# Token-mixing gated layer, then forget-gated attention, for prefill and decode

A Trainium2 kernel in raw Bass, and a series of changes to it. Each change is traced through the code, then its result is given.

The kernel streams weight units of 128 output columns through two slots of `raw`. For each unit ScalarE writes a high part with `hi` or `hi_scaled`, VectorE writes the remainder with `lo` or `lo_scaled`, and TensorE adds three products per block in `three`. The counts `raw_in0`/`raw_in1`, `hi_ready`, `lo_ready`, `hl_used` and `mm` carry a slot from DMA to split to matmul and back to DMA. A gated layer (units 0 to 63) and a layer norm come first, then a forget gate, then eight attention phases that each handle two heads while the next phase's projections run between them, then output and decode steps. Every engine runs its own program, and named semaphores order them.

## The inputs

The reference program's inputs, by name, type and shape:

~~~text
x_prompt: float32 [1, 1024, 1024]
x_sample: float32 [8, 1, 1024]
c_prompt: float32 [1, 1024]
c_sample: float32 [8, 1024]
cache_k: float32 [40, 128, 16, 64]
cache_v: float32 [40, 128, 16, 64]
cache_logf: float32 [40, 128, 16]
page_table: int32 [8, 4]
w_ada: float32 [2, 1024, 3072]
b_ada: float32 [2, 3072]
ln_g: float32 [2, 1024]
ln_b: float32 [2, 1024]
cm_w_in: float32 [1, 1024, 6144]
cm_b_in: float32 [1, 6144]
cm_ln_v_g: float32 [1, 2048]
cm_ln_v_b: float32 [1, 2048]
cm_w_s: float32 [1, 8, 128, 128]
cm_b_s: float32 [1, 8, 128]
cm_w_out: float32 [1, 2048, 1024]
cm_b_out: float32 [1, 1024]
kv_w: float32 [1024, 2064]
kv_b: float32 [2064]
fa_w_in: float32 [1, 1024, 2048]
fa_b_in: float32 [1, 2048]
fa_w_out: float32 [1, 1024, 1024]
fa_b_out: float32 [1, 1024]
~~~

## The kernel

This version passes the check below. Parts that the changes do not touch are left out, as marked.

~~~python
from contextlib import ExitStack
import concourse.bass as bass
from concourse import mybir
F32 = mybir.dt.float32
F32R = mybir.dt.float32r
BF16 = mybir.dt.bfloat16
I32 = mybir.dt.int32
ACT = mybir.ActivationFunctionType
ALU = mybir.AluOpType
AX = mybir.AxisListType
P = 128
D = 1024
KB = D // P
T = 1024
TT = T // P
NS = 8
TA = T + NS
TH = TA // 3
W = 2 * D
WB = W // P
H = 16
HD = 64
NP = 4
PAST = NP * P
HALF = 512
ALPHA = 4.0 ** 0.25
EPS = 1e-5
SCALE = HD ** -0.5
MASKED = -1e30
U_V, U_ZU, U_OUT, U_F, U_B, U_FA = 0, WB, 3 * WB, 4 * WB, 4 * WB + 1, 4 * WB + 1 + 4 * KB
U_FS = U_FA + KB
N_UNITS = U_FS
COLS = {}
# ... lines 34 to 38 left out
N_COLS = _n
def wait(eng, sem, value):
    if isinstance(value, int) and value <= 0:
        return
    eng.wait_ge(sem, value)
def settle(eng, sem):
    eng.sem_inc(sem, 1)
def trunk(nc, units, w_ada, c_t, x_t, cols_d, ws_t, bs_row, ln_rows, table, cache_k, cache_v, cache_f,
          y_out, ys_out, k_out, v_out, f_out, kqv_s_out, vn_out):
    ctx = ExitStack()
    with ctx:
        sems = {}
        def S(name):
            if name not in sems:
                sems[name] = ctx.enter_context(nc.semaphore(name))
            return sems[name]
        BASE = 16512
        R1 = BASE
        R2 = R1 + 2 * KB * TA * 4
        RW = R2 + WB * TA * 4
        R3 = RW + 6 * 4096
        RC = R3 + 45216
        def at(name, shape, dt, offset):
            return nc.alloc_sbuf_tensor_at(name, shape, dt, offset=offset)
# ... lines 63 to 78 left out
        V = at("V", [P, WB, TT, P], F32, R2 + 512)
# ... lines 80 to 186 left out
        def col(name, i=None):
            a, n = COLS[name]
            return cols[:, a:a + n] if i is None else cols[:, a + i:a + i + 1]
        def col_at(name, i):
            a, _ = COLS[name]
            return cols[:, bass.ds(a + i, 1)] if not isinstance(i, int) else col(name, i)
        def wide(ap, n):
            return ap.rearrange("p (a o) -> p a o", o=1).broadcast_to([ap.shape[0], ap.shape[1], n])
        def over(ap, n):
            return ap.rearrange("p (o b) -> p o b", o=1).broadcast_to([ap.shape[0], n, ap.shape[1]])
        ps = [ctx.enter_context(nc.psum_tensor(f"bank{i}{i + 1}", [P, 2, 512], F32)) for i in (0, 2, 4, 6)]
        def bank(b):
            return ps[b // 2][:, b % 2, :]
        SUMS = {1: 3, 2: 7, 3: 7}
        def pair(n):
            return ps[n][:, :, :].rearrange("p a b -> p (a b)")
        def third(s, t):
            return bank(3 * s + t)[:, 0:TH]
        def thirds(eng_op, s, sb, *rest):
            for t in range(3):
                last = eng_op(t, third(s, t), sb[:, t * TH:(t + 1) * TH], *rest)
            return last
        scr_x = nc.dram_tensor("scr_x", [KB, P, T], F32, kind="Internal").ap()
        scr_c = nc.dram_tensor("scr_c", [H, T], F32, kind="Internal").ap()
        scr_q = nc.dram_tensor("scr_q", [NS, D], F32, kind="Internal").ap()
        block = ctx.enter_context(nc.Block())
        @block.sync
        def _(sp):
            sp.dma_start(cT[:, :, :], c_t).then_inc(S("c_in"), 16)
            sp.dma_start(cols[:, :], cols_d).then_inc(S("cols_in"), 16)
            for a in (8, 0):
                for i in range(4):
# ... lines 219 to 225 left out
            def load(u, slot, i=None):
                wait(sp, S("lo_ready"), u - 1)
                sp.dma_start(raw[:, slot, :, :], units[u, :, :, :]).then_inc(S(f"raw_in{slot}"), 16)
# ... lines 229 to 254 left out
                sp.dma_start(xb[:, b % 2, :], x_t[:, b, 0:T]).then_inc(S(f"xb_in{b % 2}"), 16)
            load(U_F, 0)
            def load_b(m, s):
                wait(sp, S("mm"), 3 * m - 5)
                if isinstance(m, int) and m == 1:
                    sp.wait_ge(S("f_mm"), 1)
                settle(sp, S("settled"))
                load(U_B + m, s)
            for m in range(4):
                load_b(m, (m + 1) % 2)
            with sp.Fori(1, KB) as j:
                for q in range(4):
                    load_b(4 * j + q, (q + 1) % 2)
# ... lines 268 to 292 left out
            for b in range(KB):
                u = U_FS + b
                wait(sp, S("lo_ready"), U_FS)
                wait(sp, S("fs_used"), b - 1)
                sp.dma_start(raw[:, u % 2, :, :], units[U_FA + b, :, :, :]).then_inc(S(f"raw_in{u % 2}"), 16)
            for t in range(TT):
                sp.wait_ge(S("yo_ready"), t + 1)
# ... lines 300 to 306 left out
        def _(pool):
# ... lines 308 to 345 left out
            for t in range(TT):
                pool.wait_ge(S("x1f_ready"), t + 1)
                pool.dma_start(scr_x[:, :, t * P:(t + 1) * P].rearrange("k p t -> p k t"), x1f[:, t % 2, :, :])\
                    .then_inc(S(f"scr_x_out{t % 2}"), 16)
            pool.wait_ge(S("f_ready"), 1)
            pool.dma_start(f_out, fp[:, :]).then_inc(S("f_out"), 16)
            pool.wait_ge(S("c_ready"), 1)
            pool.dma_start(scr_c, fc[:, :]).then_inc(S("scr_c"), 16)
            pool.wait_ge(S("scr_c"), 16)
            def load_c(j, h):
                pool.dma_start(ckb[:, h, :], scr_c[bass.ds(2 * j + h, 1), :].broadcast_to([P, T])
                               if not isinstance(j, int) else scr_c[2 * j + h:2 * j + h + 1, :].broadcast_to([P, T]))\
                    .then_inc(S(f"ckb_in{h}"), 16)
            def store_kv(j, par):
                pool.wait_ge(S("evac"), 12 * j + 3)
                wait(pool, S("k_out"), 16 * j)
                g.tensor_tensor(kf[:, :], kq_hi[:, par, 0, :].bitcast(F32), kq_lo[:, par, 0, :].bitcast(F32), ALU.add)\
                    .then_inc(S("kf_ready"), 1)
                pool.wait_ge(S("kf_ready"), j + 1)
                pool.dma_start(k_out[j, :, :], kf[:, :]).then_inc(S("k_out"), 16)
                pool.wait_ge(S("evac"), 12 * j + 9)
                settle(pool, S("settled"))
                pool.dma_start(v_out[j, :, :], vT[:, :]).then_inc(S("v_out"), 16)
            pool.wait_ge(S("f_out"), 16)
            load_c(0, 0)
            load_c(0, 1)
            store_kv(0, 0)
            def phase(j, par):
                store_kv(j + 1, 1 - par)
                for h in range(2):
                    pool.wait_ge(S("nl_ready"), 16 * j + 15 + h)
                    load_c(j + 1, h)
            phase(0, 0)
            with pool.Fori(0, KB // 2 - 1) as i2:
                phase(2 * i2 + 1, 1)
                phase(2 * i2 + 2, 0)
            pool.wait_ge(S("evac"), 12 * KB)
            pool.dma_start(kqv_s_out, kqvzS[:, 0:3, :, :]).then_inc(S("kqv_s_out"), 16)
            pool.wait_ge(S("table_in"), 16)
            pool.wait_ge(S("lo_ready"), U_B + 4 * KB)
            pool.wait_ge(S("mm"), 12 * KB)
            pool.wait_ge(S("pv_done"), 16 * KB)
# ... lines 388 to 409 left out
        def _(act):
            A = nc.scalar.activation
            def hi(u, slot, n, free="hl_used", value=None):
                act.wait_ge(S(f"raw_in{slot}"), 16 * n)
                wait(act, S(free), u - 1 if value is None else value)
                A(w_hi[:, slot, :, :], raw[:, slot, :, :], ACT.Copy).then_inc(S("hi_ready"), 1)
            def hi_scaled(u, slot, n, free, value):
                act.wait_ge(S(f"raw_in{slot}"), 16 * n)
                wait(act, S(free), value)
                for k in range(KB):
                    last = A(w_hi[:, slot, k, :], raw[:, slot, k, :], ACT.Copy, scale=one_p[:, k:k + 1])
                last.then_inc(S("hi_ready"), 1)
            act.wait_ge(S("c_in"), 16)
            A(thc[:, :, :], cT[:, :, :], ACT.Tanh, scale=0.5).then_inc(S("thc"), 1)
            act.wait_ge(S("hs_ready"), 1)
            A(h_hi[:, :, T:TA], hsf[:, :, :], ACT.Copy).then_inc(S("hs_hi"), 1)
            hi(0, 0, 1)
            for k in range(KB):
                act.wait_ge(S("hf_ready"), k + 1)
                A(h_hi[:, k, 0:T], tmps[k % 2][:, 0:T], ACT.Copy).then_inc(S("h_hi_ready"), 1)
            def gelu_v(j, s):
                act.wait_ge(S("hl_used"), U_V + j + 1)
                wait(act, S("v_tr"), j - 1)
                wait(act, S("v_s"), j - 1)
                for t in range(3):
                    last = A(tmps[s][:, t * TH:(t + 1) * TH], third(s, t), ACT.Gelu_apprx_tanh,
                             bias=col_at("b_in", WB + j))
                last.then_inc(S("v_act"), 1)
            act.wait_ge(S("h_ready"), KB)
            for j in range(2):
                hi(j + 1, (j + 1) % 2, (j + 1) // 2 + 1)
# ... lines 441 to 447 left out
            def sqrt_s(n):
                act.wait_ge(S("s_var"), n)
                A(rsd[:, :], rsd[:, :], ACT.Sqrt).then_inc(S("s_sqrt"), 1)
            sqrt_s(1)
            def act_zu(j):
                hi(U_ZU + 2 * j + 1, 1, WB // 2 + j + 1)
                act.wait_ge(S("hl_used"), U_ZU + 2 * j + 1)
                wait(act, S("y_ready"), j)
                for t in range(3):
# ... lines 457 to 468 left out
            for k in range(WB):
                if k == 0:
                    act.wait_ge(S("y_ready"), WB)
                    act.wait_ge(S("ada_used"), 2 * WB)
                wait(act, S("y_lo_ready"), k - 1)
                A(y_tmp[:, k % 2, :], yT[:, k, :], ACT.Copy).then_inc(S("y_tmp_ready"), 1)
            for b in range(KB):
                for s in range(2):
                    u = U_OUT + 2 * b + s + 1
                    hi(u, u % 2, u // 2 + 1)
                if b == 0:
                    act.wait_ge(S("gate_ready"), 1)
                act.wait_ge(S("hl_used"), U_OUT + 2 * b + 2)
                wait(act, S("r_ready"), b)
                for t in range(3):
                    last = A(fg[:, t * TH:(t + 1) * TH], third(b % 2, t), ACT.Identity,
                             bias=gb[:, b:b + 1], scale=g1[:, b:b + 1])
                last.then_inc(S("fg_ready"), 1)
            def layer_norm_act(t, n0, dst, free):
                act.wait_ge(S("ln_var"), n0 + t + 1)
                A(lr[:, t % 2:t % 2 + 1], lr[:, t % 2:t % 2 + 1], ACT.Sqrt).then_inc(S("ln_sqrt"), 1)
                act.wait_ge(S("ln_stat"), n0 + t + 1)
                wait(act, S(free), t - 1)
                A(dst, pair(t % 2), ACT.Identity, bias=lnm[:, t % 2:t % 2 + 1], scale=lr[:, t % 2:t % 2 + 1])\
                    .then_inc(S("ln_hat"), 1)
            def x1_hi(t):
                act.wait_ge(S("x1f_ready"), t + 1)
                if t == 0:
                    act.wait_ge(S("hl_used"), U_OUT + 2 * KB)
                A(x_hi[:, :, t * P:(t + 1) * P], x1f[:, t % 2, :, :], ACT.Copy).then_inc(S("x1_hi"), 1)
            sqrt_s(2)
            for t in range(TT):
                layer_norm_act(t, 0, xhat[:, t % 2, :, :].rearrange("p a b -> p (a b)"), "ln1_back")
                if t >= 1:
                    x1_hi(t - 1)
            x1_hi(TT - 1)
            act.wait_ge(S("f_abs"), 1)
            A(fe[:, :], fe[:, :], ACT.Exp, scale=-1.0).then_inc(S("f_exp"), 1)
            act.wait_ge(S("f_exp"), 1)
            A(fe[:, :], fe[:, :], ACT.Ln, bias=1.0).then_inc(S("f_ln"), 1)
            def split_hi(j, q):
                u = U_B + 4 * j + q
                n = 2 * j + (U_B + q) // 2 + 1
                free = ("hl_used", u - 1) if isinstance(j, int) and 4 * j + q < 2 else ("mm", 12 * j + 3 * q - 3)
                (hi_scaled if q in (1, 3) else hi)(u, (U_B + q) % 2, n, *free)
            def evac_hi(j, q, half, par):
                act.wait_ge(S("mm"), 12 * j + 3 * q + half + 2)
                src = bank((q + half + 1) % 2)
                cs = slice(half * HALF, half * HALF + HALF)
                if q == 0:
                    wait(act, S("s_done"), 16 * j - 16)
                    wait(act, S("kf_ready"), j - 1)
                    settle(act, S("settled"))
                    A(kq_hi[:, par, 0, cs], src, ACT.Identity, bias=col_at("b_kqvz", j)).then_inc(S("ev_hi"), 1)
                elif q == 1:
                    act.wait_ge(S("evac"), 12 * j + 4)
                    settle(act, S("settled"))
                    A(kq_hi[:, par, 1, cs], src, ACT.Identity, bias=kqvzS[:, 1, j, 8:9]).then_inc(S("ev_hi"), 1)
                elif q == 3:
                    if half == 0:
                        act.wait_ge(S("hbz_ready"), j + 1)
                    wait(act, S("zs_done"), 2 * j + half)
                    A(zth[:, :], src, ACT.Tanh, bias=hbz2[:, 0:1], scale=0.5).then_inc(S("ev_hi"), 1)
            def v_hi(j):
                act.wait_ge(S("vt_done"), j + 1)
                wait(act, S("pv_done"), 16 * j)
                A(Vhl[:, :, :, 0, :], pair(2).rearrange("p (t h d) -> p t h d", t=TT, h=2), ACT.Copy)\
                    .then_inc(S("v_hi"), 1)
            def pt_high(j, i):
                nk = i // 2 + 1
                act.wait_ge(S("t_done"), 16 * j + i + 1)
                wait(act, S("pv_done"), 16 * j + i)
                A(pt_hi[:, 0:nk, :], pair(2)[:, 0:nk * P], ACT.Copy).then_inc(S("pt_hi"), 1)
# ... lines 542 to 547 left out
            def o_part(j, i):
                act.wait_ge(S("pv_done"), 16 * j + i + 1)
                act.wait_ge(S("rcp_ready"), 16 * j + i + 1)
                wait(act, S("o_evac"), 16 * j + i)
                A(otmp[:, :], bank(6 + i % 2)[:, HD:2 * HD], ACT.Copy, scale=rcp[:, i % 2:i % 2 + 1])\
                    .then_inc(S("otmp_ready"), 1)
            split_hi(0, 0)
            for q in range(4):
                split_hi((q + 1) // 4, (q + 1) % 4)
                if q != 2:
                    for half in range(2):
                        evac_hi(0, q, half, 0)
            act.wait_ge(S("f_out"), 16)
            v_hi(0)
            HALVES = {2: (0, 0), 5: (0, 1), 7: (1, 0), 10: (1, 1), 13: (2, 0), 15: (2, 1)}
            def phase(j, par, more):
                for i in range(16):
                    if i >= 1:
                        pt_high(j, i - 1)
                    exp(j, i)
                    if more and i in HALVES and HALVES[i][0] != 2:
                        evac_hi(j + 1, *HALVES[i], 1 - par)
                    if more and i in (0, 5, 10):
                        split_hi(j + 1, i // 5 + 1)
                    if i >= 1:
                        o_part(j, i - 1)
                pt_high(j, 15)
                o_part(j, 15)
                if more:
                    split_hi(j + 2, 0)
                    evac_hi(j + 1, 3, 0, 1 - par)
                    v_hi(j + 1)
                    evac_hi(j + 1, 3, 1, 1 - par)
            phase(0, 0, True)
            with act.Fori(0, KB // 2 - 1) as i2:
                phase(2 * i2 + 1, 1, True)
                phase(2 * i2 + 2, 0, True)
            phase(KB - 1, 1, False)
            act.wait_ge(S("y2_ready"), KB)
            act.wait_ge(S("s_done"), 16 * KB)
            act.wait_ge(S("kf_ready"), KB)
            for k in range(KB):
                A(y2_hi[:, k, :], y2T[:, k, :], ACT.Copy).then_inc(S("y2_hi"), 1)
            for b in range(KB):
# ... lines 592 to 612 left out
        def _(dve):
            v = nc.vector
            chain = [0]
            def link(ins):
                chain[0] += 1
                ins.then_inc(S("dve_chain"), 1)
                dve.wait_ge(S("dve_chain"), chain[0])
            def lo(u, slot):
                dve.wait_ge(S("hi_ready"), u + 1)
                v.tensor_tensor(w_lo[:, slot, :, :], raw[:, slot, :, :], w_hi[:, slot, :, :].bitcast(F32), ALU.subtract)\
                    .then_inc(S("lo_ready"), 1)
            def lo_scaled(u, slot):
                dve.wait_ge(S("hi_ready"), u + 1)
                for k in range(KB):
# ... lines 627 to 632 left out
            v.tensor_scalar(scT[:, :, :], scT[:, :, :], 0.5, None, ALU.mult).then_inc(S("sc_ready"), 1)
            dve.wait_ge(S("cols_in"), 16)
            v.tensor_scalar(hbz[:, :], cols[:, COLS["b_in"][0] + 2 * WB:COLS["b_in"][0] + 3 * WB], 0.5, None, ALU.mult)\
                .then_inc(S("hbz"), 1)
# ... lines 637 to 648 left out
            def h_low(k):
                dve.wait_ge(S("h_hi_ready"), k + 1)
                v.tensor_tensor(h_lo[:, k, 0:T], tmps[k % 2][:, 0:T], h_hi[:, k, 0:T].bitcast(F32), ALU.subtract)\
                    .then_inc(S("h_ready"), 1)
            for k in range(KB):
                wait(dve, S("h_ready"), k - 1)
                v.tensor_scalar(tmps[k % 2][:, 0:T], xT[:, k, 0:T], one_p[:, k:k + 1], mT[:, k, 8:9], ALU.mult, ALU.add)\
                    .then_inc(S("hf_ready"), 1)
                if k >= 1:
                    h_low(k - 1)
            h_low(KB - 1)
            dve.wait_ge(S("rs_mm"), 1)
            dve.wait_ge(S("bs_in"), 16)
            for j in range(WB):
                g = j // 2
                last = v.scalar_tensor_tensor(Cst[:, j, :], pair(3)[:, g * P:(g + 1) * P], col("v_b", j),
                                              bs_b[:, g, :], ALU.mult, ALU.add)
            last.then_inc(S("cst_ready"), 1)
            def store_v(j, s):
                dve.wait_ge(S("v_act"), j + 1)
                v.tensor_copy(vS[:, j, :], tmps[s][:, T:TA]).then_inc(S("v_s"), 1)
                dve.wait_ge(S("v_tr"), j + 1)
                v.tensor_copy(V[:, j, :, :], pair(3).rearrange("p (t c) -> p t c", c=P)).then_inc(S("v_stored"), 1)
            def stats(jq):
                dve.wait_ge(S("v_stored"), 4 * jq + 4)
                for t in range(TT):
                    last = v.bn_stats(vstat[:, t, jq, :], V[:, 4 * jq:4 * jq + 4, t, :])
                return last
            for j in range(WB):
                lo(j + 1, (j + 1) % 2)
                store_v(j, j % 2)
                if j % 4 == 3:
                    last = stats(j // 4)
            link(last)
            for t in range(TT):
                last = v.bn_aggr(mv[:, t, :], vstat[:, t, :, :].rearrange("p a b -> p (a b)"))
# ... lines 685 to 740 left out
            for k in range(WB):
                dve.wait_ge(S("y_tmp_ready"), k + 1)
                if k == 0:
                    dve.wait_ge(S("hl_used"), U_OUT)
                v.tensor_tensor(y_lo[:, k, :], yT[:, k, :], y_tmp[:, k % 2, :].bitcast(F32), ALU.subtract)\
                    .then_inc(S("y_lo_ready"), 1)
                dve.wait_ge(S("y_lo_ready"), k + 1)
                v.tensor_copy(y_hi[:, k, :], yT[:, k, :]).then_inc(S("y_split"), 1)
            def gates(layer, bname):
                a = 24 * layer + 16
                link(v.tensor_scalar(g1[:, :], mT[:, a:a + 8, 8], 1.0, None, ALU.add))
                v.tensor_scalar(gS[:, :, :], mT[:, a:a + 8, 0:NS], 1.0, None, ALU.add)
                link(v.tensor_tensor(gb[:, :], g1[:, :], col(bname), ALU.mult))
            dve.wait_ge(S("ada_ev"), WB)
            gates(0, "b_out")
            v.tensor_scalar(one_p[:, :], mT[:, 32:40, 8], 1.0, None, ALU.add).then_inc(S("gate_ready"), 1)
            for b in range(KB):
                for s in range(2):
                    u = U_OUT + 2 * b + s + 1
                    lo(u, u % 2)
                dve.wait_ge(S("fg_ready"), b + 1)
                dve.wait_ge(S(f"xb_in{b % 2}"), 16 * (b // 2 + 1))
                v.tensor_scalar(rS[:, b, :], bank(3 * (b % 2) + 2)[:, TH - NS:TH], col("b_out", b), None, ALU.add)
                v.scalar_tensor_tensor(rT[:, b, :], xb[:, b % 2, :], ALPHA, fg[:, 0:T], ALU.mult, ALU.add)\
                    .then_inc(S("r_ready"), 1)
            dve.wait_ge(S("r_ready"), KB)
            def residual_s(x):
                link(v.tensor_tensor(rS[:, :, :], rS[:, :, :], gS[:, :, :], ALU.mult))
                link(v.scalar_tensor_tensor(rS[:, :, :], x, ALPHA, rS[:, :, :], ALU.mult, ALU.add))
# ... lines 770 to 776 left out
            def layer_norm_stats(t, n0):
                dve.wait_ge(S("ln_tr"), n0 + t + 1)
                for h in range(2):
                    last = v.bn_stats(lst[:, h, :], ps[t % 2][:, h, :])
                link(last)
                wait(dve, S("ln_hat"), n0 + t - 1)
                link(v.bn_aggr(lmv[:, t % 2, :], lst[:, :, :].rearrange("p a b -> p (a b)")))
                v.tensor_scalar(lr[:, t % 2:t % 2 + 1], lmv[:, t % 2, 1:2], EPS, None, ALU.add)\
                    .then_inc(S("ln_var"), 1)
                dve.wait_ge(S("ln_sqrt"), n0 + t + 1)
                link(v.reciprocal(lr[:, t % 2:t % 2 + 1], lr[:, t % 2:t % 2 + 1]))
                v.scalar_tensor_tensor(lnm[:, t % 2:t % 2 + 1], lmv[:, t % 2, 0:1], -1.0, lr[:, t % 2:t % 2 + 1],
                                       ALU.mult, ALU.mult).then_inc(S("ln_stat"), 1)
            def x1_back(t):
                dve.wait_ge(S("ln1_back"), t + 1)
                if t >= 2:
                    dve.wait_ge(S(f"scr_x_out{t % 2}"), 16 * (t // 2))
                    dve.wait_ge(S("x1_hi"), t - 1)
                    dve.wait_ge(S("x1_ready"), t - 1)
                for k in range(KB):
                    last = v.tensor_scalar(x1f[:, t % 2, k, :], pair(2 + t % 2)[:, k * P:(k + 1) * P],
                                           col("ln_g", k), col("ln_b", k), ALU.mult, ALU.add)
                last.then_inc(S("x1f_ready"), 1)
            def x1_lo(t):
                dve.wait_ge(S("x1_hi"), t + 1)
                v.tensor_tensor(x_lo[:, :, t * P:(t + 1) * P], x1f[:, t % 2, :, :],
                                x_hi[:, :, t * P:(t + 1) * P].bitcast(F32), ALU.subtract).then_inc(S("x1_ready"), 1)
            for t in range(TT):
                layer_norm_stats(t, 0)
                if t >= 1:
                    x1_back(t - 1)
                if t >= 2:
                    x1_lo(t - 2)
            x1_back(TT - 1)
            x1_lo(TT - 2)
            x1_lo(TT - 1)
            dve.wait_ge(S("f_mm"), 1)
            for half in range(2):
                v.tensor_scalar(fp[:, half * HALF:(half + 1) * HALF], bank(half)[0:H, :], cols[0:H, COLS["b_f"][0]:COLS["b_f"][0] + 1],
                                None, ALU.add)
            link(v.tensor_scalar(fp[:, T:TA], bank(2)[0:H, 0:NS], cols[0:H, COLS["b_f"][0]:COLS["b_f"][0] + 1], None, ALU.add))
            v.tensor_scalar(fe[:, :], fp[:, :], -1.0, None, ALU.mult).then_inc(S("f_neg"), 1)
            dve.wait_ge(S("f_neg"), 1)
            v.tensor_tensor(fe[:, :], fe[:, :], fp[:, :], ALU.max).then_inc(S("f_abs"), 1)
            v.memset(f_ones[:, :], 1.0)
            dve.wait_ge(S("f_ln"), 1)
            v.scalar_tensor_tensor(fp[:, :], fp[:, :], 0.0, fe[:, :], ALU.min, ALU.subtract).then_inc(S("f_ready"), 1)
            dve.wait_ge(S("f_ready"), 1)
            v.tensor_copy(fS[:, :], fp[:, T:TA])
            link(v.tensor_tensor_scan(fc[:, :], f_ones[:, :], fp[:, 0:T], 0.0, ALU.mult, ALU.add))
            v.tensor_scalar(fc[:, :], fc[:, :], -1.0 / SCALE, None, ALU.mult).then_inc(S("c_ready"), 1)
            def split_lo(j, q):
                (lo_scaled if q in (1, 3) else lo)(U_B + 4 * j + q, (U_B + q) % 2)
            def evac_s(j, q):
                dve.wait_ge(S("mm"), 12 * j + 3 * q + 1)
                v.tensor_scalar(kqvzS[:, q, j, :], bank(q % 2)[:, 0:9], col_at("b_kqvz", q * KB + j), None, ALU.add)\
                    .then_inc(S("evac"), 1)
                if q == 3:
                    dve.wait_ge(S("evac"), 12 * j + 3 * q + 1)
                    wait(dve, S("ev_hi"), 6 * j)
                    v.tensor_scalar(hbz2[:, :], kqvzS[:, 3, j, 8:9], 0.5, None, ALU.mult).then_inc(S("hbz_ready"), 1)
            EV = {0: 0, 1: 2, 3: 4}
            def evac_lo(j, q, half, par):
                src = bank((q + half + 1) % 2)
                cs = slice(half * HALF, half * HALF + HALF)
                if q == 2:
                    dve.wait_ge(S("mm"), 12 * j + 3 * q + half + 2)
                    wait(dve, S("v_out"), 16 * j)
                    wait(dve, S("vt_done"), j)
                    v.tensor_scalar(vT[:, cs], src, col_at("b_kqvz", 2 * KB + j), None, ALU.add).then_inc(S("evac"), 1)
                    return
                dve.wait_ge(S("ev_hi"), 6 * j + EV[q] + half + 1)
                if q == 0:
                    v.scalar_tensor_tensor(kq_lo[:, par, 0, cs], src, col_at("b_kqvz", j),
                                           kq_hi[:, par, 0, cs].bitcast(F32), ALU.add, ALU.subtract).then_inc(S("evac"), 1)
                elif q == 1:
                    v.scalar_tensor_tensor(kq_lo[:, par, 1, cs], src, kqvzS[:, 1, j, 8:9],
                                           kq_hi[:, par, 1, cs].bitcast(F32), ALU.add, ALU.subtract).then_inc(S("evac"), 1)
                else:
                    wait(dve, S("zs_done"), 2 * j + half)
                    if isinstance(j, int) and j == 0:
                        for t in range(2):
                            dve.wait_ge(S(f"scr_x_out{t}"), 16 * TT // 2)
                    v.tensor_scalar(zb[:, :], src, kqvzS[:, 3, j, 8:9], 0.5, ALU.add, ALU.mult).then_inc(S("evac"), 1)
                    dve.wait_ge(S("evac"), 12 * j + 3 * q + half + 2)
                    v.scalar_tensor_tensor(y2T[:, j, cs], zth[:, :], 1.0, zb[:, :], ALU.add, ALU.mult)\
                        .then_inc(S("zs_done"), 1)
            def v_lo(j):
                dve.wait_ge(S("v_hi"), j + 1)
                v.tensor_tensor(Vhl[:, :, :, 1, :], pair(2).rearrange("p (t h d) -> p t h d", t=TT, h=2),
                                Vhl[:, :, :, 0, :].bitcast(F32), ALU.subtract).then_inc(S("v_hl"), 1)
# ... lines 868 to 885 left out
            def o_full(j, i):
                dve.wait_ge(S("otmp_ready"), 16 * j + i + 1)
                if i == 0:
                    wait(dve, S("ot_done"), j)
                v.scalar_tensor_tensor(otok[:, i // 2, (i % 2) * HD:(i % 2 + 1) * HD], bank(6 + i % 2)[:, 0:HD],
                                       rcp[:, i % 2:i % 2 + 1], otmp[:, :], ALU.mult, ALU.add).then_inc(S("o_evac"), 1)
            def gate_o(j):
                dve.wait_ge(S("ot_done"), j + 1)
                dve.wait_ge(S("zs_done"), 2 * j + 2)
                v.tensor_tensor(y2T[:, j, :], pair(1), y2T[:, j, :], ALU.mult).then_inc(S("y2_ready"), 1)
            split_lo(0, 0)
            for q in range(4):
                split_lo((q + 1) // 4, (q + 1) % 4)
                evac_s(0, q)
                for half in range(2):
                    evac_lo(0, q, half, 0)
            v_lo(0)
            HALVES = {2: (0, 0), 5: (0, 1), 7: (1, 0), 10: (1, 1), 13: (2, 0), 15: (2, 1)}
            def phase(j, par, more):
                for i in range(16):
                    logits(j, i)
                    if i >= 1:
                        pt_low(j, i - 1)
                    if more and i == 0:
                        evac_s(j + 1, 0)
                    if more and i in HALVES:
                        evac_lo(j + 1, *HALVES[i], 1 - par)
                    if more and i in (5, 10):
                        evac_s(j + 1, i // 5)
                    if more and i in (0, 5, 10):
                        split_lo(j + 1, i // 5 + 1)
                    if i >= 1:
                        o_full(j, i - 1)
                pt_low(j, 15)
                o_full(j, 15)
                if more:
                    evac_s(j + 1, 3)
                    split_lo(j + 2, 0)
                    evac_lo(j + 1, 3, 0, 1 - par)
                    v_lo(j + 1)
                gate_o(j)
                if more:
                    evac_lo(j + 1, 3, 1, 1 - par)
            phase(0, 0, True)
            with dve.Fori(0, KB // 2 - 1) as i2:
                phase(2 * i2 + 1, 1, True)
                phase(2 * i2 + 2, 0, True)
            phase(KB - 1, 1, False)
            gates(1, "fa_b_out")
            for k in range(KB):
                dve.wait_ge(S("y2_hi"), k + 1)
                v.tensor_tensor(y2_lo[:, k, :], y2T[:, k, :], y2_hi[:, k, :].bitcast(F32), ALU.subtract)\
                    .then_inc(S("y2_split"), 1)
            for b in range(KB):
# ... lines 940 to 979 left out
            link(v.scalar_tensor_tensor(Ld[:, 0:PAST], bank(5), SCALE, cd[:, 0:PAST], ALU.mult, ALU.subtract))
            v.tensor_reduce(dn[:, 0:1], Ld[:, :], AX.X, ALU.max, negate=True).then_inc(S("d_max"), 1)
            dve.wait_ge(S("d_exp"), 1)
            link(v.reciprocal(dn[:, 1:2], dn[:, 1:2]))
# ... lines 984 to 1014 left out
        def _(pe):
            mm = nc.tensor.matmul
            def three(out, lhs_hi, lhs_lo, rhs_hi, rhs_lo, first, last):
                mm(out, lhs_lo, rhs_hi, start=first, stop=False)
                mm(out, lhs_hi, rhs_lo, start=False, stop=False)
                return mm(out, lhs_hi, rhs_hi, start=False, stop=last)
# ... lines 1021 to 1031 left out
            last.then_inc(S("rs_mm"), 1)
            def block_a(u, slot, s, k0=0, rhs=(h_hi, h_lo), nk=KB, waits=None):
                pe.wait_ge(S("lo_ready"), u + 1)
                for k in range(KB):
                    if waits:
                        pe.wait_ge(S(waits), k0 + k + 1)
                    for t in range(3):
                        last = three(third(s, t), w_hi[:, slot, k, :], w_lo[:, slot, k, :],
                                     rhs[0][:, k0 + k, t * TH:(t + 1) * TH], rhs[1][:, k0 + k, t * TH:(t + 1) * TH],
                                     k0 + k == 0, k0 + k == nk - 1)
                return last
            def transpose_v(j, s):
                pe.wait_ge(S("v_act"), j + 1)
                wait(pe, S("v_stored"), j)
                for t in range(TT):
                    last = nc.tensor.transpose(pair(3)[:, t * P:(t + 1) * P], tmps[s][:, t * P:(t + 1) * P], ident[:, :])
                last.then_inc(S("v_tr"), 1)
            pe.wait_ge(S("consts"), 5)
            pe.wait_ge(S("h_ready"), KB)
            pe.wait_ge(S("cst_ready"), 1)
            def block_v(j, s):
                wait(pe, S("v_act"), j - 1)
                last = block_a(j, s, s)
                last.then_inc(S("hl_used"), 1)
            block_v(0, 0)
            block_v(1, 1)
            transpose_v(0, 0)
            with pe.Fori(1, WB // 2) as i:
                for s in range(2):
                    block_v(2 * i + s, s)
                    transpose_v(2 * i + s - 1, 1 - s)
            transpose_v(WB - 1, 1)
            def sample_sums(n):
                for i in range(2):
                    pe.wait_ge(S("s_sum"), 2 * n - 1 + i)
                    mm(bank(SUMS[n])[:, 0:NS], ones[:, :], red[:, :], start=True, stop=True).then_inc(S("s_mm"), 1)
            sample_sums(1)
            def block_zu(j, s):
                wait(pe, S("z_silu"), j) if not isinstance(j, int) or j else pe.wait_ge(S("v_act"), WB)
                last = block_a(U_ZU + 2 * j, 0, 0)
                last.then_inc(S("hl_used"), 1)
                pe.wait_ge(S("vcur_ready"), j + 1)
                wait(pe, S("sgm_ready"), j) if not isinstance(j, int) or j else pe.wait_ge(S("v_stored"), WB)
                g = j // 2 if isinstance(j, int) else None
                for t in range(TT):
# ... lines 1077 to 1082 left out
                else:
                    pe.wait_ge(S("s_var"), 1)
                block_a(U_ZU + 2 * j + 1, 1, 1).then_inc(S("hl_used"), 1)
                for a in range(2):
                    pe.wait_ge(S(f"ada_ring_in{a}"), 16 * (j + 1))
# ... lines 1088 to 1093 left out
            with pe.Fori(1, WB // 2) as i:
                block_zu.g = i
                for s in range(2):
                    block_zu(2 * i + s, s)
            def block_out(b, s, waits=None):
                if b < 2:
                    pe.wait_ge(S("z_silu" if b == 0 else "ada_ev"), WB)
                    if b == 1:
                        pe.wait_ge(S("u_act"), WB)
                else:
                    pe.wait_ge(S("r_ready"), b - 1)
                block_a(U_OUT + 2 * b, 0, s, 0, (y_hi, y_lo), WB, waits).then_inc(S("hl_used"), 1)
                last = block_a(U_OUT + 2 * b + 1, 1, s, KB, (y_hi, y_lo), WB, waits)
                last.then_inc(S("hl_used"), 1)
            for b in range(KB):
                block_out(b, b % 2, "y_split" if b == 0 else None)
            pe.wait_ge(S("r_ready"), KB)
            sample_sums(2)
            def ln_forward(t, src, n0):
                wait(pe, S("ln_hat"), n0 + t - 1)
                for k in range(KB):
                    last = nc.tensor.transpose(pair(t % 2)[:, k * P:(k + 1) * P], src[:, k, t * P:(t + 1) * P], ident[:, :])
                last.then_inc(S("ln_tr"), 1)
# ... lines 1117 to 1130 left out
            def sample_cols(out, slot, src):
                for k in range(KB):
                    last = mm(out, raw[:, slot, k, :], src[:, k, :], start=(k == 0), stop=(k == KB - 1))
                return last
            def token_step(out, slot, half, k):
                cs = slice(half * HALF, half * HALF + HALF)
                return three(out, w_hi[:, slot, k, :], w_lo[:, slot, k, :], x_hi[:, k, cs], x_lo[:, k, cs],
                             k == 0, k == KB - 1)
# ... lines 1139 to 1141 left out
            for half in range(2):
                for k in range(KB):
                    last = token_step(bank(half), 0, half, k)
            last.then_inc(S("hl_used"), 1)
            sample_cols(bank(2)[:, 0:9], 0, x1S).then_inc(S("f_mm"), 1)
            def step(j, q, n):
                slot = (U_B + q) % 2
                half, k = divmod(n, KB)
                if n == 0:
                    wait(pe, S("evac"), 12 * j + 3 * q - 1)
                    pe.wait_ge(S("lo_ready"), U_B + 4 * j + q + 1)
                    last = sample_cols(bank(q % 2)[:, 0:9], slot, hS if q in (1, 3) else x1S)
                    last.then_inc(S("mm"), 1)
                if k == 0:
                    wait(pe, S("evac"), 12 * j + 3 * q + half)
                last = token_step(bank((q + half + 1) % 2), slot, half, k)
                if k == KB - 1:
                    last.then_inc(S("mm"), 1)
            def transpose_vt(j):
                pe.wait_ge(S("evac"), 12 * j + 9)
                wait(pe, S("pt_ready"), 16 * j)
                for t in range(TT):
                    last = nc.tensor.transpose(pair(2)[:, t * P:(t + 1) * P], vT[:, t * P:(t + 1) * P], ident[:, :])
                last.then_inc(S("vt_done"), 1)
            def scores(j, i, par):
                qt, h = divmod(i, 2)
                nk = qt + 1
# ... lines 1169 to 1193 left out
            def values(j, i):
# ... lines 1195 to 1199 left out
                for k in range(nk):
                    mm(out[:, 0:2 * HD], pt_hi[:, k, :], Vhl[:, k, h, :, :].rearrange("p a d -> p (a d)"),
                       start=(k == 0), stop=False)
                    last = mm(out[:, 0:HD], pt_lo[:, k, :], Vhl[:, k, h, 0, :], start=False, stop=(k == nk - 1))
                last.then_inc(S("pv_done"), 1)
            for q in range(4):
                for n in range(16):
                    if q == 0 and n == 0:
                        pe.wait_ge(S("f_ready"), 1)
                    step(0, q, n)
            transpose_vt(0)
            def phase(j, par, more):
                for i in range(16):
                    if i >= 1:
                        transpose_p(j, i - 1)
                    scores(j, i, par)
                    if more:
                        for n in range(3 * i, 3 * i + 3):
                            step(j + 1, n // 16, n % 16)
                    if i >= 1:
                        values(j, i - 1)
                def z_steps(a, b):
                    for n in range(a, b):
                        if more:
                            step(j + 1, 3, n)
                transpose_p(j, 15)
                z_steps(0, 4)
                values(j, 15)
                z_steps(4, 8)
                if more:
                    transpose_vt(j + 1)
                z_steps(8, 12)
                pe.wait_ge(S("o_evac"), 16 * j + 16)
                for t in range(TT):
                    last = nc.tensor.transpose(pair(1)[:, t * P:(t + 1) * P], otok[:, t, :], ident[:, :])
                last.then_inc(S("ot_done"), 1)
                z_steps(12, 16)
            phase(0, 0, True)
            with pe.Fori(0, KB // 2 - 1) as i2:
                phase(2 * i2 + 1, 1, True)
                phase(2 * i2 + 2, 0, True)
            phase(KB - 1, 1, False)
            for b in range(KB):
                slot = (U_FA + b) % 2
                pe.wait_ge(S("lo_ready"), U_FA + b + 1)
                for half in range(2):
                    cs = slice(half * HALF, half * HALF + HALF)
                    if b == 0:
# ... lines 1248 to 1255 left out
            for n, q in enumerate((1, 0, 2)):
# ... lines 1257 to 1260 left out
                last.then_inc(S("tok_mm"), 1)
            mm(bank(2)[0:NS, 0:H], fS[:, :], ident[0:H, 0:H], start=True, stop=True).then_inc(S("fs_mm"), 1)
            pe.wait_ge(S("tok_ready"), 3)
            pe.wait_ge(S("fpg_in"), 16 * NP * NS)
# ... lines 1265 to 1277 left out
            for p in range(NP):
                nc.tensor.transpose(bank(4)[:, p * P:(p + 1) * P], Ld[:, p * P:(p + 1) * P], ident[:, :])
            mm(bank(5)[0:NS, 0:P], pdx[:, :], ident[:, :], start=True, stop=True).then_inc(S("d_tr"), 1)
            pe.wait_ge(S("d_pt"), 1)
            for b in range(NS):
# ... lines 1283 to 1301 left out
def kernel(**inputs):
# ... lines 1303 to 1306 left out
    def blocks(w):
        k, n = w.shape
        return w.reshape(k // D, KB, P, n // P, P).transpose(3, 0, 2, 1, 4)
# ... lines 1310 to 1324 left out
    def feature(v):
        return np.ascontiguousarray(v).reshape(-1, P).T
# ... lines 1327 to 1354 left out
    args = [nc.dram_tensor(k, a.shape, mybir.dt.from_np(a.dtype), kind="ExternalInput").ap() for k, a in arrays.items()]
    args += [nc.dram_tensor(k, s, F32, kind="ExternalOutput").ap() for k, s in outs.items()]
    trunk(nc, *args)
    r = run(nc, [arrays], core_ids=[0]).results[0]
    def rows(a):
        return np.ascontiguousarray(a.transpose(2, 0, 1)).reshape(1, T, H, HD)
    def decode(a):
        return np.ascontiguousarray(a.transpose(2, 1, 0)).reshape(NS, 1, -1)
# ... lines 1363 to 1369 left out
~~~

## The check

Each version is built for the chip and then run in the instruction-level simulator with its race detector on. The run must end, and the outputs must be finite and agree with the reference within bounds. A version can fail by a data race (a PSUM bank conflict among them), a semaphore race, a deadlock, NaN or inf, wrong values, a read of memory that it has not written, or a refusal by the build. The simulator fills memory that was never written with NaN and refuses most reads of bytes that still belong to an earlier tile.

## Change 1, to the kernel above

~~~diff
--- before.py
+++ after.py
@@ -472,10 +472,13 @@
                     act.wait_ge(S("ada_used"), 2 * WB)
                 wait(act, S("y_lo_ready"), k - 1)
                 A(y_tmp[:, k % 2, :], yT[:, k, :], ACT.Copy).then_inc(S("y_tmp_ready"), 1)
+                if k == 2:
+                    hi(U_OUT + 1, 1, U_OUT // 2 + 1)
             for b in range(KB):
                 for s in range(2):
                     u = U_OUT + 2 * b + s + 1
-                    hi(u, u % 2, u // 2 + 1)
+                    if u > U_OUT + 1:
+                        hi(u, u % 2, u // 2 + 1)
                 if b == 0:
                     act.wait_ge(S("gate_ready"), 1)
                 act.wait_ge(S("hl_used"), U_OUT + 2 * b + 2)
@@ -496,6 +499,12 @@
                 if t == 0:
                     act.wait_ge(S("hl_used"), U_OUT + 2 * KB)
                 A(x_hi[:, :, t * P:(t + 1) * P], x1f[:, t % 2, :, :], ACT.Copy).then_inc(S("x1_hi"), 1)
+            def split_hi(j, q):
+                u = U_B + 4 * j + q
+                n = 2 * j + (U_B + q) // 2 + 1
+                free = ("hl_used", u - 1) if isinstance(j, int) and 4 * j + q < 2 else ("mm", 12 * j + 3 * q - 3)
+                (hi_scaled if q in (1, 3) else hi)(u, (U_B + q) % 2, n, *free)
+            split_hi(0, 0)
             sqrt_s(2)
             for t in range(TT):
                 layer_norm_act(t, 0, xhat[:, t % 2, :, :].rearrange("p a b -> p (a b)"), "ln1_back")
@@ -506,11 +515,6 @@
             A(fe[:, :], fe[:, :], ACT.Exp, scale=-1.0).then_inc(S("f_exp"), 1)
             act.wait_ge(S("f_exp"), 1)
             A(fe[:, :], fe[:, :], ACT.Ln, bias=1.0).then_inc(S("f_ln"), 1)
-            def split_hi(j, q):
-                u = U_B + 4 * j + q
-                n = 2 * j + (U_B + q) // 2 + 1
-                free = ("hl_used", u - 1) if isinstance(j, int) and 4 * j + q < 2 else ("mm", 12 * j + 3 * q - 3)
-                (hi_scaled if q in (1, 3) else hi)(u, (U_B + q) % 2, n, *free)
             def evac_hi(j, q, half, par):
                 act.wait_ge(S("mm"), 12 * j + 3 * q + half + 2)
                 src = bank((q + half + 1) % 2)
@@ -551,7 +555,6 @@
                 wait(act, S("o_evac"), 16 * j + i)
                 A(otmp[:, :], bank(6 + i % 2)[:, HD:2 * HD], ACT.Copy, scale=rcp[:, i % 2:i % 2 + 1])\
                     .then_inc(S("otmp_ready"), 1)
-            split_hi(0, 0)
             for q in range(4):
                 split_hi((q + 1) // 4, (q + 1) % 4)
                 if q != 2:
@@ -657,6 +660,7 @@
                 if k >= 1:
                     h_low(k - 1)
             h_low(KB - 1)
+            lo(1, 1)
             dve.wait_ge(S("rs_mm"), 1)
             dve.wait_ge(S("bs_in"), 16)
             for j in range(WB):
@@ -675,7 +679,8 @@
                     last = v.bn_stats(vstat[:, t, jq, :], V[:, 4 * jq:4 * jq + 4, t, :])
                 return last
             for j in range(WB):
-                lo(j + 1, (j + 1) % 2)
+                if j + 2 <= U_ZU:
+                    lo(j + 2, j % 2)
                 store_v(j, j % 2)
                 if j % 4 == 3:
                     last = stats(j // 4)
@@ -746,6 +751,8 @@
                     .then_inc(S("y_lo_ready"), 1)
                 dve.wait_ge(S("y_lo_ready"), k + 1)
                 v.tensor_copy(y_hi[:, k, :], yT[:, k, :]).then_inc(S("y_split"), 1)
+                if k == 2:
+                    lo(U_OUT + 1, 1)
             def gates(layer, bname):
                 a = 24 * layer + 16
                 link(v.tensor_scalar(g1[:, :], mT[:, a:a + 8, 8], 1.0, None, ALU.add))
@@ -757,7 +764,8 @@
             for b in range(KB):
                 for s in range(2):
                     u = U_OUT + 2 * b + s + 1
-                    lo(u, u % 2)
+                    if u > U_OUT + 1:
+                        lo(u, u % 2)
                 dve.wait_ge(S("fg_ready"), b + 1)
                 dve.wait_ge(S(f"xb_in{b % 2}"), 16 * (b // 2 + 1))
                 v.tensor_scalar(rS[:, b, :], bank(3 * (b % 2) + 2)[:, TH - NS:TH], col("b_out", b), None, ALU.add)
@@ -801,8 +809,12 @@
                 dve.wait_ge(S("x1_hi"), t + 1)
                 v.tensor_tensor(x_lo[:, :, t * P:(t + 1) * P], x1f[:, t % 2, :, :],
                                 x_hi[:, :, t * P:(t + 1) * P].bitcast(F32), ALU.subtract).then_inc(S("x1_ready"), 1)
+            def split_lo(j, q):
+                (lo_scaled if q in (1, 3) else lo)(U_B + 4 * j + q, (U_B + q) % 2)
             for t in range(TT):
                 layer_norm_stats(t, 0)
+                if t == 2:
+                    split_lo(0, 0)
                 if t >= 1:
                     x1_back(t - 1)
                 if t >= 2:
@@ -814,7 +826,9 @@
             for half in range(2):
                 v.tensor_scalar(fp[:, half * HALF:(half + 1) * HALF], bank(half)[0:H, :], cols[0:H, COLS["b_f"][0]:COLS["b_f"][0] + 1],
                                 None, ALU.add)
-            link(v.tensor_scalar(fp[:, T:TA], bank(2)[0:H, 0:NS], cols[0:H, COLS["b_f"][0]:COLS["b_f"][0] + 1], None, ALU.add))
+            v.tensor_scalar(fp[:, T:TA], bank(2)[0:H, 0:NS], cols[0:H, COLS["b_f"][0]:COLS["b_f"][0] + 1], None, ALU.add)\
+                .then_inc(S("f_evac"), 1)
+            dve.wait_ge(S("f_evac"), 1)
             v.tensor_scalar(fe[:, :], fp[:, :], -1.0, None, ALU.mult).then_inc(S("f_neg"), 1)
             dve.wait_ge(S("f_neg"), 1)
             v.tensor_tensor(fe[:, :], fe[:, :], fp[:, :], ALU.max).then_inc(S("f_abs"), 1)
@@ -1047,14 +1061,13 @@
                     last = nc.tensor.transpose(pair(3)[:, t * P:(t + 1) * P], tmps[s][:, t * P:(t + 1) * P], ident[:, :])
                 last.then_inc(S("v_tr"), 1)
             pe.wait_ge(S("consts"), 5)
-            pe.wait_ge(S("h_ready"), KB)
+            def block_v(j, s, waits=None):
+                wait(pe, S("v_act"), j - 1)
+                last = block_a(j, s, s, waits=waits)
+                last.then_inc(S("hl_used"), 1)
+            block_v(0, 0, "h_ready")
+            block_v(1, 1)
             pe.wait_ge(S("cst_ready"), 1)
-            def block_v(j, s):
-                wait(pe, S("v_act"), j - 1)
-                last = block_a(j, s, s)
-                last.then_inc(S("hl_used"), 1)
-            block_v(0, 0)
-            block_v(1, 1)
             transpose_v(0, 0)
             with pe.Fori(1, WB // 2) as i:
                 for s in range(2):
@@ -1205,7 +1218,7 @@
             for q in range(4):
                 for n in range(16):
                     if q == 0 and n == 0:
-                        pe.wait_ge(S("f_ready"), 1)
+                        pe.wait_ge(S("f_evac"), 1)
                     step(0, q, n)
             transpose_vt(0)
             def phase(j, par, more):
~~~

The change starts several hi and lo weight splits earlier, lets block_v(0, 0) wait on h_ready block by block, and gates the first step on a new f_evac instead of f_ready. Two things are to be checked: whether lo_ready rises exactly once per unit across every lo and split_lo call, and whether f_evac orders all that f_ready ordered before the first step and evac_hi.

`split_lo(0, 0)` resolves to `lo(65, 1)`, since `U_B` is 65 and `(U_B + q) % 2` is 1. The diff adds that call under `if t == 2:`, after unit 64 in the `b` loop, and it brings `lo_ready` to 66. The call before dve's `for q in range(4):` still stands, so unit 65 is split twice and `lo_ready` reaches 67 with only units 0 to 65 done.

sp's `load_b(2, 1)` fills `raw` slot 1 with unit 67 once `mm` is 1 and `lo_ready` is 66. The first split supplies the 66, and `step(0, 0, 0)` supplies `mm` after `f_evac`. dve reaches its second split after the scan and `c_ready`, and waits only for `hi_ready` 66, long true. It reads `raw` slot 1 with nothing ordering it against that DMA.

The surplus count also meets the 67 that `step(0, 1, 0)` wants before unit 66 is split, but that step waits first for `evac` at 2, which dve raises only after that split. `f_evac` does cover banks 0 to 2: its increment sits on the last of three evacuations in a FIFO queue. The repeated read of slot 1 remains unordered.

Verdict: it fails with a data race.

Result: the version failed with a data race.

~~~text
RaceCondition: Single-core race (core 0)
READ(raw_49) without proper synchronization with prior op WRITE(raw_49) that updates raw_in1 to 544, but this READ only waited on raw_in1 >= 528. The prior op is SDMA packets on HWDGE queue of SP (qSPDynamicHW) engines 0,1,2,3,4,5,6,7,8,9,10,11,12,13,14,15 (#121 on engine 0).
Prior Instruction I-307 :  SP DMACopy wait:S[lo_ready]>=66 out=[dt.float32@raw_49_set+1024:[[2048, 128], [1, 1024]]] in=[dt.float32@units_set+8781824:[[1024, 128], [1, 1024]]] queue=qSPDynamicHW mode=Copy oob_is_err=True cce_op=AluOpType.bypass single_packet=False ant_dge_precooked=True  update:S[raw_in1]+=16
[cut]
~~~

## Change 2, to the kernel above

~~~diff
--- before.py
+++ after.py
@@ -258,7 +258,7 @@
                 wait(sp, S("mm"), 3 * m - 5)
                 if isinstance(m, int) and m == 1:
                     sp.wait_ge(S("f_mm"), 1)
-                settle(sp, S("settled"))
+                sp.wait_ge(S("cols_in"), 16)
                 load(U_B + m, s)
             for m in range(4):
                 load_b(m, (m + 1) % 2)
@@ -364,7 +364,7 @@
                 pool.wait_ge(S("kf_ready"), j + 1)
                 pool.dma_start(k_out[j, :, :], kf[:, :]).then_inc(S("k_out"), 16)
                 pool.wait_ge(S("evac"), 12 * j + 9)
-                settle(pool, S("settled"))
+                pool.wait_ge(S("scr_c"), 16)
                 pool.dma_start(v_out[j, :, :], vT[:, :]).then_inc(S("v_out"), 16)
             pool.wait_ge(S("f_out"), 16)
             load_c(0, 0)
@@ -375,10 +375,10 @@
                 for h in range(2):
                     pool.wait_ge(S("nl_ready"), 16 * j + 15 + h)
                     load_c(j + 1, h)
-            phase(0, 0)
-            with pool.Fori(0, KB // 2 - 1) as i2:
-                phase(2 * i2 + 1, 1)
-                phase(2 * i2 + 2, 0)
+            with pool.Fori(0, 3) as jj:
+                for par in range(2):
+                    phase(2 * jj + par, par)
+            phase(6, 0)
             pool.wait_ge(S("evac"), 12 * KB)
             pool.dma_start(kqv_s_out, kqvzS[:, 0:3, :, :]).then_inc(S("kqv_s_out"), 16)
             pool.wait_ge(S("table_in"), 16)
~~~

The change replaces settle in load_b and store_kv with waits on cols_in and scr_c, and rolls the pool phases into one loop of three pairs plus phase(6, 0). Two things are to be checked: whether the raw and v_out transfers stay ordered behind their mm and evac waits without the settled increment, and whether the new loop issues each store_kv and load_c once with the right parity.

`settle` is `eng.sem_inc(sem, 1)`: it raises a count and holds nothing back. In `load_b` the wait for `mm` at `3 * m - 5`, the `f_mm` wait for m = 1 and `load`'s wait for `lo_ready` at `u - 1` all stay in front of the DMA. Unit m - 2 used the same slot, and its `sample_cols` read of `raw` raises `mm` to 3(m - 2) + 1 = 3m - 5. In `store_kv`, `evac` at `12 * j + 9` still precedes the `v_out` transfer; three counts each for q = 0, 1 and 2 make 9, so both halves of `vT` are written. The new waits ask for one completed DMA each, `cols_in` 16 and `scr_c` 16, and pool has already waited for the latter.

The loop gives `2 * jj + par` = 0 to 5 with `par` = j % 2, then `phase(6, 0)`. With `store_kv(0, 0)` in front, `store_kv` runs once for 0 to 7 at parity j % 2, and `load_c` covers rows 2 to 15 after rows 0 and 1. At a runtime zero `k_out` is awaited at 16 and `nl_ready` at 15 and 16, the values of the peeled phase.

Verdict: it passes the check.

Result: the version passed the check.

## Change 3, to the kernel above

This one passes the check and is taken as given; a later change starts from it.

~~~diff
--- before.py
+++ after.py
@@ -814,7 +814,9 @@
             for half in range(2):
                 v.tensor_scalar(fp[:, half * HALF:(half + 1) * HALF], bank(half)[0:H, :], cols[0:H, COLS["b_f"][0]:COLS["b_f"][0] + 1],
                                 None, ALU.add)
-            link(v.tensor_scalar(fp[:, T:TA], bank(2)[0:H, 0:NS], cols[0:H, COLS["b_f"][0]:COLS["b_f"][0] + 1], None, ALU.add))
+            v.tensor_scalar(fp[:, T:TA], bank(2)[0:H, 0:NS], cols[0:H, COLS["b_f"][0]:COLS["b_f"][0] + 1], None, ALU.add)\
+                .then_inc(S("f_evac"), 1)
+            dve.wait_ge(S("f_evac"), 1)
             v.tensor_scalar(fe[:, :], fp[:, :], -1.0, None, ALU.mult).then_inc(S("f_neg"), 1)
             dve.wait_ge(S("f_neg"), 1)
             v.tensor_tensor(fe[:, :], fe[:, :], fp[:, :], ALU.max).then_inc(S("f_abs"), 1)
~~~

## Change 4, to the kernel above

~~~diff
--- before.py
+++ after.py
@@ -578,11 +578,11 @@
                     evac_hi(j + 1, 3, 0, 1 - par)
                     v_hi(j + 1)
                     evac_hi(j + 1, 3, 1, 1 - par)
-            phase(0, 0, True)
-            with act.Fori(0, KB // 2 - 1) as i2:
-                phase(2 * i2 + 1, 1, True)
-                phase(2 * i2 + 2, 0, True)
-            phase(KB - 1, 1, False)
+            with act.Fori(0, 3) as jj:
+                for par in range(2):
+                    phase(2 * jj + par, par, True)
+            phase(6, 0, "last")
+            phase(7, 1, False)
             act.wait_ge(S("y2_ready"), KB)
             act.wait_ge(S("s_done"), 16 * KB)
             act.wait_ge(S("kf_ready"), KB)
@@ -920,7 +920,7 @@
                 o_full(j, 15)
                 if more:
                     evac_s(j + 1, 3)
-                    split_lo(j + 2, 0)
+                    split_lo(j + 2, 0) if isinstance(more, bool) else lo(U_FA, U_FA % 2)
                     evac_lo(j + 1, 3, 0, 1 - par)
                     v_lo(j + 1)
                 gate_o(j)
~~~

The change rolls the act phases into a loop of three pairs followed by phases 6 and 7, and gives dve a lo(U_FA) branch for a non-boolean more. Two things are to be checked: whether the act waits hold the right values when j is a runtime zero, and whether act's split_hi(8, 0) and the lo that dve takes in its unchanged loop agree on unit and slot.

act's loop gives j = `2 * jj + par` = 0 to 5 with `par` = j % 2, then 6 and 7, the eight phases of the peeled form. At j = 0 the peeled call passed an int, and `wait` drops values of zero or less. Now the same expressions become `wait_ge`: `pv_done` at `16 * j + i` in `pt_high`, `rcp_ready` at `16 * j + max(i - 1, 0)` in `exp`, `o_evac` at `16 * j + i` in `o_part`, and in `evac_hi(j + 1, 0, ...)` `s_done` at 16(j + 1) - 16 and `kf_ready` at (j + 1) - 1. Their smallest value is 0, which a semaphore meets from the start. `split_hi(j + 1, q)` has 4(j + 1) + q of at least 5, so it waits on `mm` for int and runtime j alike.

In phase 6 act runs `split_hi(8, 0)`: unit 65 + 32 = 97, slot 1, n = 16 + 32 + 1 = 49, `mm` at 96 - 3 = 93. The string `"last"` only has to be truthy there. dve's loop still passes `True`, a bool, so its phase 6 takes `split_lo(8, 0)`, which is `lo(97, 1)`. That waits for `hi_ready` 98, the count act reaches with unit 97 after units 94 to 96.

Verdict: it passes the check.

Result: the version passed the check.

## Change 5, on top of change 3

~~~diff
--- before.py
+++ after.py
@@ -472,10 +472,13 @@
                     act.wait_ge(S("ada_used"), 2 * WB)
                 wait(act, S("y_lo_ready"), k - 1)
                 A(y_tmp[:, k % 2, :], yT[:, k, :], ACT.Copy).then_inc(S("y_tmp_ready"), 1)
+                if k == 2:
+                    hi(U_OUT + 1, 1, U_OUT // 2 + 1)
             for b in range(KB):
                 for s in range(2):
                     u = U_OUT + 2 * b + s + 1
-                    hi(u, u % 2, u // 2 + 1)
+                    if u > U_OUT + 1:
+                        hi(u, u % 2, u // 2 + 1)
                 if b == 0:
                     act.wait_ge(S("gate_ready"), 1)
                 act.wait_ge(S("hl_used"), U_OUT + 2 * b + 2)
@@ -496,6 +499,12 @@
                 if t == 0:
                     act.wait_ge(S("hl_used"), U_OUT + 2 * KB)
                 A(x_hi[:, :, t * P:(t + 1) * P], x1f[:, t % 2, :, :], ACT.Copy).then_inc(S("x1_hi"), 1)
+            def split_hi(j, q):
+                u = U_B + 4 * j + q
+                n = 2 * j + (U_B + q) // 2 + 1
+                free = ("hl_used", u - 1) if isinstance(j, int) and 4 * j + q < 2 else ("mm", 12 * j + 3 * q - 3)
+                (hi_scaled if q in (1, 3) else hi)(u, (U_B + q) % 2, n, *free)
+            split_hi(0, 0)
             sqrt_s(2)
             for t in range(TT):
                 layer_norm_act(t, 0, xhat[:, t % 2, :, :].rearrange("p a b -> p (a b)"), "ln1_back")
@@ -506,11 +515,6 @@
             A(fe[:, :], fe[:, :], ACT.Exp, scale=-1.0).then_inc(S("f_exp"), 1)
             act.wait_ge(S("f_exp"), 1)
             A(fe[:, :], fe[:, :], ACT.Ln, bias=1.0).then_inc(S("f_ln"), 1)
-            def split_hi(j, q):
-                u = U_B + 4 * j + q
-                n = 2 * j + (U_B + q) // 2 + 1
-                free = ("hl_used", u - 1) if isinstance(j, int) and 4 * j + q < 2 else ("mm", 12 * j + 3 * q - 3)
-                (hi_scaled if q in (1, 3) else hi)(u, (U_B + q) % 2, n, *free)
             def evac_hi(j, q, half, par):
                 act.wait_ge(S("mm"), 12 * j + 3 * q + half + 2)
                 src = bank((q + half + 1) % 2)
@@ -551,7 +555,6 @@
                 wait(act, S("o_evac"), 16 * j + i)
                 A(otmp[:, :], bank(6 + i % 2)[:, HD:2 * HD], ACT.Copy, scale=rcp[:, i % 2:i % 2 + 1])\
                     .then_inc(S("otmp_ready"), 1)
-            split_hi(0, 0)
             for q in range(4):
                 split_hi((q + 1) // 4, (q + 1) % 4)
                 if q != 2:
@@ -657,6 +660,7 @@
                 if k >= 1:
                     h_low(k - 1)
             h_low(KB - 1)
+            lo(1, 1)
             dve.wait_ge(S("rs_mm"), 1)
             dve.wait_ge(S("bs_in"), 16)
             for j in range(WB):
@@ -675,7 +679,8 @@
                     last = v.bn_stats(vstat[:, t, jq, :], V[:, 4 * jq:4 * jq + 4, t, :])
                 return last
             for j in range(WB):
-                lo(j + 1, (j + 1) % 2)
+                if j + 2 <= U_ZU:
+                    lo(j + 2, j % 2)
                 store_v(j, j % 2)
                 if j % 4 == 3:
                     last = stats(j // 4)
@@ -746,6 +751,8 @@
                     .then_inc(S("y_lo_ready"), 1)
                 dve.wait_ge(S("y_lo_ready"), k + 1)
                 v.tensor_copy(y_hi[:, k, :], yT[:, k, :]).then_inc(S("y_split"), 1)
+                if k == 2:
+                    lo(U_OUT + 1, 1)
             def gates(layer, bname):
                 a = 24 * layer + 16
                 link(v.tensor_scalar(g1[:, :], mT[:, a:a + 8, 8], 1.0, None, ALU.add))
@@ -757,7 +764,8 @@
             for b in range(KB):
                 for s in range(2):
                     u = U_OUT + 2 * b + s + 1
-                    lo(u, u % 2)
+                    if u > U_OUT + 1:
+                        lo(u, u % 2)
                 dve.wait_ge(S("fg_ready"), b + 1)
                 dve.wait_ge(S(f"xb_in{b % 2}"), 16 * (b // 2 + 1))
                 v.tensor_scalar(rS[:, b, :], bank(3 * (b % 2) + 2)[:, TH - NS:TH], col("b_out", b), None, ALU.add)
@@ -801,8 +809,12 @@
                 dve.wait_ge(S("x1_hi"), t + 1)
                 v.tensor_tensor(x_lo[:, :, t * P:(t + 1) * P], x1f[:, t % 2, :, :],
                                 x_hi[:, :, t * P:(t + 1) * P].bitcast(F32), ALU.subtract).then_inc(S("x1_ready"), 1)
+            def split_lo(j, q):
+                (lo_scaled if q in (1, 3) else lo)(U_B + 4 * j + q, (U_B + q) % 2)
             for t in range(TT):
                 layer_norm_stats(t, 0)
+                if t == 2:
+                    split_lo(0, 0)
                 if t >= 1:
                     x1_back(t - 1)
                 if t >= 2:
@@ -827,8 +839,6 @@
             v.tensor_copy(fS[:, :], fp[:, T:TA])
             link(v.tensor_tensor_scan(fc[:, :], f_ones[:, :], fp[:, 0:T], 0.0, ALU.mult, ALU.add))
             v.tensor_scalar(fc[:, :], fc[:, :], -1.0 / SCALE, None, ALU.mult).then_inc(S("c_ready"), 1)
-            def split_lo(j, q):
-                (lo_scaled if q in (1, 3) else lo)(U_B + 4 * j + q, (U_B + q) % 2)
             def evac_s(j, q):
                 dve.wait_ge(S("mm"), 12 * j + 3 * q + 1)
                 v.tensor_scalar(kqvzS[:, q, j, :], bank(q % 2)[:, 0:9], col_at("b_kqvz", q * KB + j), None, ALU.add)\
@@ -895,7 +905,6 @@
                 dve.wait_ge(S("ot_done"), j + 1)
                 dve.wait_ge(S("zs_done"), 2 * j + 2)
                 v.tensor_tensor(y2T[:, j, :], pair(1), y2T[:, j, :], ALU.mult).then_inc(S("y2_ready"), 1)
-            split_lo(0, 0)
             for q in range(4):
                 split_lo((q + 1) // 4, (q + 1) % 4)
                 evac_s(0, q)
@@ -1049,14 +1058,13 @@
                     last = nc.tensor.transpose(pair(3)[:, t * P:(t + 1) * P], tmps[s][:, t * P:(t + 1) * P], ident[:, :])
                 last.then_inc(S("v_tr"), 1)
             pe.wait_ge(S("consts"), 5)
-            pe.wait_ge(S("h_ready"), KB)
+            def block_v(j, s, waits=None):
+                wait(pe, S("v_act"), j - 1)
+                last = block_a(j, s, s, waits=waits)
+                last.then_inc(S("hl_used"), 1)
+            block_v(0, 0, "h_ready")
+            block_v(1, 1)
             pe.wait_ge(S("cst_ready"), 1)
-            def block_v(j, s):
-                wait(pe, S("v_act"), j - 1)
-                last = block_a(j, s, s)
-                last.then_inc(S("hl_used"), 1)
-            block_v(0, 0)
-            block_v(1, 1)
             transpose_v(0, 0)
             with pe.Fori(1, WB // 2) as i:
                 for s in range(2):
@@ -1207,7 +1215,7 @@
             for q in range(4):
                 for n in range(16):
                     if q == 0 and n == 0:
-                        pe.wait_ge(S("f_ready"), 1)
+                        pe.wait_ge(S("f_evac"), 1)
                     step(0, q, n)
             transpose_vt(0)
             def phase(j, par, more):
~~~

The change moves several hi and lo weight splits earlier, lets block_v(0, 0) wait on h_ready block by block, and gates the first step on f_evac instead of f_ready. Two things are to be checked: whether each moved lo follows its hi in unit order without a circular wait, and whether f_evac orders all that f_ready ordered before the first step and evac_hi.

dve splits unit 1 by `lo(1, 1)`, then `lo(j + 2, j % 2)` for j = 0 to 14, so units 1 to 16 come once each in slot u % 2. `lo(1, 1)` needs act's `hi` of unit 1, which waits for `h_ready` 8 from the preceding `h_low(KB - 1)`. `hi` of unit j + 2 needs `hl_used` j + 1, hence block j, and `gelu_v(j)` needs `v_tr` and `v_s` at j - 1, which `store_v(j - 2)` has passed. Unit 49 follows copy k = 2 on both engines and needs `hl_used` 48; unit 65 needs 64, and its later `split_lo(0, 0)` is gone. None of these waits points forward.

`block_v(0, 0, "h_ready")` waits for k + 1 before each k. Both first blocks use banks 0 to 5, while `cst_ready` still precedes `transpose_v(0, 0)`, which overwrites `pair(3)`.

`f_evac` sits on the last of three evacuations, and the first step overwrites banks 0 and 1. `evac_hi` follows `mm` and act's own `Ln`, and writes `kq_hi` or `zth`; dve's remaining gate arithmetic uses `fp`, `fe`, `f_ones`, `fS` and `fc`. `v_hi(0)` still waits for `f_out`.

Verdict: it passes the check.

Result: the version passed the check.

## Change 6, on top of change 5

~~~diff
--- before.py
+++ after.py
@@ -660,7 +660,6 @@
                 if k >= 1:
                     h_low(k - 1)
             h_low(KB - 1)
-            lo(1, 1)
             dve.wait_ge(S("rs_mm"), 1)
             dve.wait_ge(S("bs_in"), 16)
             for j in range(WB):
~~~

The change removes the call lo(1, 1) that dve makes before its waits on rs_mm and bs_in. Two things are to be checked: whether w_lo slot 1 holds the low part of unit 1 before block_v(1, 1) reads it, and whether lo_ready still reaches, unit by unit, the counts for which block_a and load wait.

In the version it starts from, unit 1 gets its low part from `lo(1, 1)`, and dve's loop runs `lo(j + 2, j % 2)`, which covers units 2 to 16. Without the call, the first split after `h_low(KB - 1)` is `lo(2, 0)`, into slot 0, and slot 1 is next addressed by `lo(3, 1)` at j = 1.

`lo(3, 1)` waits for `hi_ready` 4. act's `hi` of unit 3 waits for `hl_used` 2, and the second increment of `hl_used` comes from `block_v(1, 1)` itself. So slot 1 of `w_lo` cannot be filled before that block runs.

`lo_ready` stands at 1 after unit 0. `lo(2, 0)` itself waits only for `hi` of unit 2, hence `load` of unit 2 (`lo_ready` 1) and `hl_used` 1 from `block_v(0, 0)`; it raises `lo_ready` to 2. `block_a` waits for `u + 1` = 2, so this increment, which belongs to unit 2, admits unit 1. The first product in `three` is `mm(out, lhs_lo, rhs_hi, ...)` with `w_lo[:, 1, 0, :]`, which holds no low part of unit 1. Every later count is also one short, but this read comes first.

Verdict: it reads memory that it has not written, or goes out of bounds.

Result: the version read memory that it had not written, or went out of bounds.

~~~text
RuntimeError: Attempt to read data for sbuf tensor w_lo_51 (id: 8) accessed memory that's uninitialized
~~~
